# A change to a kernel

A Trainium2 kernel in Tile for eight cores. Each change is traced through the code before it is run; then its result is given, and at the end why.

## The inputs

From the reference program:

~~~python
D_MODEL = 1024
BATCH = 1
SEQ = 512
DEPTH = 1
CHUNK = 64
EPS = 1e-6
A_HEADS = 8
A_DK = 128
A_DV = 256
CONV_W = 4
B_HEADS = 4
B_DK = 256
B_DV = 512
ROPE_BASE = 10000.0
D_FF = 4 * D_MODEL
A_QK = A_HEADS * A_DK
A_V = A_HEADS * A_DV
B_QK = B_HEADS * B_DK
B_V = B_HEADS * B_DV
IN_SIZES = (A_QK, A_QK, A_V, A_V, A_HEADS, A_HEADS, B_QK, B_QK, B_V, B_V, D_MODEL, D_MODEL)
D_IN = sum(IN_SIZES)
kernel_name = "hybrid_gdn_retention_sandwich_block"
_drawn_inputs = setup_float32
def setup_float32(seed: int = 0) -> dict:
    key = jax.random.key(0)
    ks = jax.random.split(key, 16)
    L = DEPTH
    def nrm(k, shape, fan_in):
        return jax.random.normal(k, shape, jnp.float32) * fan_in ** -0.5
    def gain(k, shape):
        return 1.0 + 0.05 * jax.random.normal(k, shape, jnp.float32)
    x = jax.random.normal(ks[0], (BATCH, SEQ, D_MODEL), jnp.float32)
    dt = jnp.exp(jax.random.uniform(ks[8], (L, A_HEADS), jnp.float32,
                                    minval=math.log(1e-3), maxval=math.log(1e-1)))
    dt_bias = dt + jnp.log(-jnp.expm1(-dt))
    a_log = jnp.log(jax.random.uniform(ks[9], (L, A_HEADS), jnp.float32, minval=1.0, maxval=16.0))
    return {
        "x": x,
        "norm_mix_pre": gain(ks[1], (L, D_MODEL)),
        "norm_mix_post": gain(ks[2], (L, D_MODEL)),
        "norm_mlp_pre": gain(ks[3], (L, D_MODEL)),
        "norm_mlp_post": gain(ks[4], (L, D_MODEL)),
        "w_in": nrm(ks[5], (L, D_MODEL, D_IN), D_MODEL),
        "conv_a": nrm(ks[6], (L, CONV_W, 2 * A_QK + A_V), CONV_W),
        "a_log": a_log,
        "dt_bias": dt_bias,
        "norm_a": gain(ks[7], (L, A_DV)),
        "norm_b": gain(ks[10], (L, B_V)),
        "w_br_a": nrm(ks[11], (L, A_V, D_MODEL), A_V),
        "w_br_b": nrm(ks[12], (L, B_V, D_MODEL), B_V),
        "w_out": nrm(ks[13], (L, D_MODEL, D_MODEL), D_MODEL),
        "w_up": nrm(ks[14], (L, D_MODEL, D_FF), D_MODEL),
        "w_down": nrm(ks[15], (L, D_FF, D_MODEL), D_FF),
    }
def setup_float32(seed=0):
    import zlib
    import numpy as np
    out = dict(_drawn_inputs(seed))
    spreads = {}
    factors = {}
    for name, (base, spread) in spreads.items():
        noise = np.random.default_rng([zlib.crc32(name.encode()), seed]).standard_normal(out[name].shape)
        drawn = base * np.exp(spread * noise) if base else spread * noise
        out[name] = __import__('jax').numpy.asarray(drawn.astype(out[name].dtype))
    for name, factor in factors.items():
        out[name] = (out[name] * factor).astype(out[name].dtype)
    return out
def setup_inputs():
    return {k: jnp.asarray(v).astype(jnp.bfloat16) for k, v in setup_float32(0).items()}
~~~

## The kernel

This version passes the check below. Parts that the changes do not touch are left out, as marked.

~~~python
import math
import ml_dtypes
import numpy as np
import concourse.bass as bass
from concourse import mybir
BF = mybir.dt.bfloat16
F32 = mybir.dt.float32
ACT = mybir.ActivationFunctionType
ALU = mybir.AluOpType
GROUP = [list(range(8))]
P = 128
T = 512
D = 1024
KT = 8
EPS = 1e-6
O_QA, O_KA, O_VA, O_ZA, O_BD = 0, 1024, 2048, 4096, 6144
O_QB, O_KB, O_VB, O_GB, O_GA, O_GBB = 6160, 7184, 8208, 10256, 12304, 13328
def input_shard_spec():
    c = ("core_a", "core_b", "hbm")
    return {
        "w_br_a": (None, None, c),
        "w_br_b": (None, None, c),
        "w_up": (None, None, c),
        "w_down": (None, c, None),
    }
# ... lines 26 to 46 left out
def _core_tables():
    tab = np.zeros((8, P, 16 + T), np.float32)
    j = np.arange(P)[:, None]
    i = np.arange(T)[None, :]
    for c in range(8):
        h = c // 2
        lg = math.log1p(-(2.0 ** (-5.0 - h)))
        tab[c, :, c] = 1.0
        tab[c, :, 16:] = np.exp(lg * np.abs(i - j)) * (i // 64 >= j // 64) / 16.0
        tab[c, :, 8 + 2 * h : 10 + 2 * h] = 1.0
    return tab
def kernel(tc, ins, outs):
# ... lines 59 to 74 left out
    ):
        def table(name):
            return tc.keep_in_program_order(nc.scalar.preload_act_table_set(name))
        xin = ap.tile([P, 4, D], BF, name="xin", tag="ysa")
        idt = cp.tile([P, P], BF, name="idt")
        vst = cp.tile([52, P], BF, name="vst")
# ... lines 81 to 88 left out
        adt = cp.tile([P, 2, 8], BF, name="adt")
        core = cp.tile([P, 16 + T], F32, name="core")
# ... lines 91 to 95 left out
        def load_w(name, off, n):
            t = wp.tile([P, KT, n], BF, name=name, tag=name)
            nc.sync.dma_start(out=t[:], in_=win[:, :, bass.ds(off, n)])
            return t
        w_bd = wp.tile([P, KT, 16], BF, name="w_bd")
# ... lines 101 to 107 left out
        bf = cp.tile([P, 9 * P], BF, name="bfc")
# ... lines 109 to 115 left out
        rot = cp.tile([P, 2 * T + P + 64], BF, name="rot")
# ... lines 117 to 122 left out
        w_vb = load_w("w_vb", pid * 256 + O_VB, 256)
        w_za = load_w("w_za", pid * 256 + O_ZA, 256)
        w_ga = load_w("w_ga", pid * 128 + O_GA, 128)
        w_gg = load_w("w_gg", pid * 128 + O_GBB, 128)
        xown = cp.tile([64, D], BF, name="xown")
        for hf in range(2):
            nc.sync.dma_start(out=xown[hf * 32 : hf * 32 + 32, :], in_=ins["x"][0, bass.ds(pid * 32 + hf * 256, 32), :])
        wq = cp.tile([P, 256], BF, name="wq")
        for q in range(4):
            nc.sync.dma_start(out=wq[32 * q : 32 * q + 32, :], in_=ins["norm_mlp_post"][0:1, q * 256 : (q + 1) * 256].broadcast_to([32, 256]))
        def load_rows(name, src, tag):
            t = wp.tile([P, 2, D], BF, name=name, tag=tag)
            nc.sync.dma_start(out=t[:], in_=src.rearrange("(k p) c -> p k c", p=P))
            return t
        def load_cols(src, tag):
            t = wp.tile([P, 8, P], BF, name="w_br", tag=tag)
            nc.sync.dma_start(out=t[:], in_=src.rearrange("(k p) c -> p k c", p=P))
            return [t[:, k, :] for k in range(8)]
        w_brb = load_cols(ins["w_br_b"][0, 0:1024, :], "w_ka") + load_cols(ins["w_br_b"][0, 1024:, :], "w_qa")
        w_bra = wp.tile([P, 16, P], BF, name="w_bra", tag="w_va")
        nc.sync.dma_start(out=w_bra[:], in_=ins["w_br_a"][0].rearrange("(k p) c -> p k c", p=P))
        w_bra = [w_bra[:, k, :] for k in range(16)]
        w_up = []
        for h in range(2):
            t = wp.tile([P, KT, 256], BF, name=f"w_up{h}", tag=("w_gb", "w_za")[h])
            nc.sync.dma_start(out=t[:], in_=ins["w_up"][0, :, h * 256 : (h + 1) * 256].rearrange("(k p) c -> p k c", p=P))
            w_up.append(t)
        w_dn = [load_rows(f"w_dn{h}", ins["w_down"][0, h * 256 : (h + 1) * 256, :], ("w_qk", "w_vb")[h]) for h in range(2)]
        ones_bf = cp.tile([P, P], BF, name="ones_bf")
        nc.vector.memset(ones_bf[:], 1.0)
        ones_f = cp.tile([P, P], F32, name="ones_f")
        nc.vector.memset(ones_f[:], 1.0)
        mhalf = cp.tile([P, 4], F32, name="mhalf")
        nc.vector.memset(mhalf[:], -0.5)
        id4 = ident.unsqueeze(1).broadcast_to([P, 4, P])
        fc = cp.tile([P, 4 * P], F32, name="fc")
        nc.gpsimd.tensor_copy(fc[:, 0 : 2 * P], bf[:, 0 : 2 * P])
        nc.gpsimd.tensor_copy(fc[:, 2 * P : 3 * P], ident)
        nc.gpsimd.tensor_copy(fc[:, 3 * P :], rot[:, 2 * T : 2 * T + P])
        ident_f, blk_f = fc[:, 2 * P : 3 * P], fc[:, 3 * P :]
        incl_f = fc[:, 0:P]
        strict_f = fc[:, P : 2 * P]
        vec = cp.tile([P, 52], F32, name="vec")
# ... lines 166 to 168 left out
        v_na, v_nb = vec[:, 48:50], vec[:, 50:52]
        def rstd(dst, src, n):
            nc.scalar.activation(dst, src, ACT.Ln, bias=EPS, scale=1.0 / n)
            nc.scalar.activation(dst, dst, ACT.Exp, scale=-0.5)
        xnT = ap.tile([P, KT, T], BF, name="xnT", tag="xn")
        xps = {}
        def evac_x(h):
            c = slice(h * 256, h * 256 + 256)
            for jj in (0, 3, 1, 2):
                src = xps[h, jj]
                if jj == 0 or jj == 1 or (h == 1 and jj == 2):
                    nc.vector.tensor_tensor(xnT[:, 2 * jj : 2 * jj + 2, c], src[:], v_mix_pre[:, 2 * jj : 2 * jj + 2].unsqueeze(2).broadcast_to([P, 2, 256]), ALU.mult)
                else:
                    for i in range(2):
                        j = 2 * jj + i
                        nc.scalar.activation(xnT[:, j, c], src[:, i, :], ACT.Copy, scale=v_mix_pre[:, j : j + 1])
        ss = cp.tile([P, 4, 2], F32, name="ss")
        rs = cp.tile([P, 4], F32, name="rs")
        dgx = tp.tile([P, 4, P], BF, name="dgx", tag="l2d")
        junk = [tp.tile([P, D], BF, name="junk", tag="rn") for _ in range(2)]
        def x_square(t):
            nc.scalar.activation(junk[0][:, 0:512], xin[:, t, 0:512], ACT.Square, accum_out=ss[:, t, 0:1])
            nc.vector.scalar_tensor_tensor(junk[1][:, 0:512], xin[:, t, 512:], 1.0, xin[:, t, 512:], ALU.mult, ALU.mult, accum_out=ss[:, t, 1:2])
        def x_add(t):
            nc.vector.tensor_tensor(ss[:, t, 0:1], ss[:, t, 0:1], ss[:, t, 1:2], ALU.add)
            rstd(rs[:, t : t + 1], ss[:, t, 0:1], D)
        def x_tile(t):
            nc.vector.tensor_scalar(dgx[:, t, :], ident, rs[:, t : t + 1], None, ALU.mult)
            for j in range(KT):
                nc.tensor.matmul(xps[t // 2, j // 2][:, j % 2, (t % 2) * P : (t % 2 + 1) * P], xin[:, t, j * P : (j + 1) * P], dgx[:, t, :], start=True, stop=True)
        MANUAL = {mybir.EngineType.Activation, mybir.EngineType.DVE, mybir.EngineType.PE}
        with tc.manual_schedule(engines=MANUAL):
            warm = sm.tile([P, P], F32, name="warm", tag="sm")
            for _ in range(36):
                nc.tensor.matmul(warm[:], ones_bf[:], ones_bf[:], start=True, stop=True)
            v0ps = pj.tile([P, 8], BF, name="v0ps", tag="pj")
# ... lines 205 to 207 left out
            for h in range(2):
                for jj in range(4):
                    late = h == 1 and jj > 0
                    xps[h, jj] = (pj if late else sm).tile([P, 2, 256], F32, name=f"xps{h}{jj}", tag="pj" if late else "sm")
# ... lines 212 to 224 left out
        def g_proj_half(ws, hf, done):
            ps = pj.tile([P, 2, 256], F32, name="ps", tag="pj")
            for i, (w, c0) in enumerate(ws):
                for k in range(KT):
                    nc.tensor.matmul(ps[:, i, :], w[:, k, c0 : c0 + P], xnT[:, k, hf * 256 : hf * 256 + 256], start=(k == 0), stop=(k == KT - 1))
                    if k == 3 or (k == 7 and i == 0):
                        yield
            done(ps[:].rearrange("p a b -> p (a b)"))
            yield
        def g_proj(w, c0, done):
            ps = pj.tile([P, T], F32, name="ps", tag="pj")
            for k in range(KT):
                nc.tensor.matmul(ps[:], w[:, k, c0 : c0 + P], xnT[:, k, :], start=(k == 0), stop=(k == KT - 1))
                if k in (1, 3, 5):
                    yield
            done(ps)
            yield
        clock = [0, 0]
        queue = []
        def defer(n, fn):
            clock[1] += 1
            queue.append((clock[0] + n, clock[1], fn))
        def flush():
            while True:
                due = sorted(q for q in queue if q[0] <= clock[0])
                if not due:
                    break
                queue.remove(due[0])
                due[0][2]()
        def pump(n):
            for _ in range(n):
                flush()
                next(fill, None)
                clock[0] += 1
        def conv_taps(taps, eng):
            dg = tp.tile([P, 4, P], BF, name="cdg")
            for j in range(4):
                eng.tensor_scalar(dg[:, j, :], ident, taps[:, j : j + 1], None, ALU.mult)
            return dg
        def evac_raw(ps):
            raw = tp.tile([P, T + 4], BF, name="rawb")
            nc.vector.memset(raw[:, 0:4], 0.0)
            nc.scalar.copy(raw[:, 4:], ps[:])
            return raw
        def g_conv(raw, dg):
            acc = pj.tile([P, T], F32, name="ps", tag="pj")
            for j in range(4):
                nc.tensor.matmul(acc[:], dg[:, j, :], raw[:, j + 1 : j + 1 + T], start=(j == 0), stop=(j == 3))
                if j == 1:
                    yield
            e = tp.tile([P, T], F32, name="sil_e")
            nc.scalar.activation(e[:], acc[:], ACT.Tanh, scale=0.5)
            return acc, e
        def pool_conv(ps, w):
            acc = tp.tile([P, T], F32, name="vacc")
            tap = ap.tile([P, 3, T], BF, name="vtap")
            for j in range(3):
                nc.scalar.activation(tap[:, j, :], ps[:], ACT.Copy, scale=w[:, j : j + 1])
            nc.scalar.activation(acc[:], ps[:], ACT.Copy, scale=w[:, 3:4])
            for j in range(3):
                nc.gpsimd.tensor_tensor(acc[:, 3 - j :], acc[:, 3 - j :], tap[:, j, : T - 3 + j], ALU.add)
            return acc
        def tanh_half(acc):
            e = tp.tile([P, T], F32, name="sil_e")
            nc.scalar.activation(e[:], acc[:], ACT.Tanh, scale=0.5)
            return e
        def silu2(dst, acc, e):
            nc.vector.scalar_tensor_tensor(dst, e[:], 1.0, acc[:], ALU.add, ALU.mult)
        def l2_sq(src2):
            sq = tp.tile([P, T], BF, name="sq")
            nc.scalar.activation(sq[:], src2, ACT.Square, scale=0.5)
            return sq
        def l2_sum(sq):
            ps = sm.tile([P, 4], F32, name="l2s", tag="sm")
            for n in range(4):
                nc.tensor.matmul(ps[:, n : n + 1], sq[:, n * P : (n + 1) * P], ones_bf[:, 0:1], start=True, stop=True)
            r = tp.tile([P, 4], F32, name="l2r")
            nc.vector.tensor_scalar(r[:], ps[:], EPS, None, ALU.add)
            r2 = tp.tile([P, 4], F32, name="l2r2")
            nc.gpsimd.tensor_tensor(r2[:], r[:], mhalf[:], ALU.pow)
            return r2
        def l2_diag(r2, scale):
            dg = tp.tile([P, 4, P], BF, name="l2d")
            for n in range(4):
                nc.vector.tensor_scalar(dg[:, n, :], ident, r2[:, n : n + 1], 0.5 * scale, ALU.mult, ALU.mult)
            return dg
        def l2_mul(dst, src2, dg):
            pb = sm.tile([P, T], F32, name="l2b", tag="sm")
            nc.tensor.matmul(pb[:], ones_bf[:], dg[:].rearrange("p a b -> p (a b)"), start=True, stop=True)
            nc.vector.tensor_tensor(dst, src2, pb[:], ALU.mult)
        kT = ap.tile([P, T], BF, name="kT")
        qT = ap.tile([P, T], BF, name="qT")
        kc = ap.tile([P, T], BF, name="kc", tag="kc")
        qc = ap.tile([P, T], BF, name="qc", tag="qc")
        vT = ap.tile([P, 2, T], BF, name="vT")
        qe = ap.tile([P, T], BF, name="qe")
        at = ap.tile([P, 4, P], BF, name="at")
        vbe = ap.tile([P, 4, 256], BF, name="vbe")
        vb = ap.tile([P, 4, 256], BF, name="vb")
        gsB = ap.tile([P, 2, 2, 256], BF, name="gsB")
        gsA = ap.tile([P, 2, T], BF, name="gsA")
        gate = ap.tile([P, 2, 2, 256], BF, name="gate")
        og = ap.tile([P, 4, 2, P], F32, name="og")
        sqa = ap.tile([P, 4, 2, P], BF, name="sqa")
        xo = ap.tile([P, KT, 64], F32, name="xo")
        xw = ap.tile([P, KT, 64], F32, name="xw")
        dT = ap.tile([P, 4, P], F32, name="dT", tag="dT")
        eT = ap.tile([P, T], F32, name="eT", tag="eT")
        hbeta = ap.tile([P, 4], F32, name="hbeta")
        ha = ap.tile([P, 2, 2, 256], BF, name="ha")
        hb = ap.tile([P, 2, 2, 256], BF, name="hb")
        hnab = cp.tile([P, 4], F32, name="hnab")
        def collective(stream, dst, src, **kw):
            with tc.collective(replica_groups=GROUP, shared_outs=[dst], sems=1, stream=stream) as cc:
                (recv,) = cc.sems
                inc = cc.remote_dma_broadcast_einops(dst, src, remote_sem=recv, **kw)
                cc.wait_inc(recv, inc, acquire=[dst])
        def filler():
            box = {}
            def gate_silu(dst):
                def fin(ps):
                    e = tp.tile([P, T], F32, name="sil_e")
                    nc.scalar.activation(e[:], ps[:], ACT.Tanh, scale=0.5)
                    def post():
                        silu2(dst, ps, e)
                    defer(2, post)
                return fin
            def conv_v(h):
                def fin(ps):
                    acc = pool_conv(ps, c_v[h])
                    box[h] = acc
                return fin
            def silu_v(h):
                box[2 + h] = tanh_half(box[h])
                defer(1, lambda: silu2(vT[:, h, :], box[h], box[2 + h]))
            def vals(hf):
                for t in (2 * hf, 2 * hf + 1):
                    ps = pj.tile([P, 256], F32, name="psv", tag="pj")
                    for k in range(KT):
                        nc.tensor.matmul(ps[:], xnT[:, k, t * P : (t + 1) * P], w_vb[:, k, :], start=(k == 0), stop=(k == KT - 1))
                        if k == 3:
                            yield
                    nc.scalar.copy(vb[:, t, :], ps[:])
                    yield
            pT = {}
            def scores(hf):
                q1 = hf * 256 + 256
                for u in range(hf + 1):
                    ps = pj.tile([P, 2, 256], F32, name="ps", tag="pj")
                    ts = [(t, max(hf * 256, t * P)) for t in (2 * u, 2 * u + 1)]
                    for t, q0 in ts:
                        for k in range(2):
                            nc.tensor.matmul(ps[:, t - 2 * u, 0 : q1 - q0], kq[:, 1, k, t * P : (t + 1) * P], kq[:, 0, k, q0:q1], start=(k == 0), stop=(k == 1))
                    for t, q0 in ts:
                        pt = ap.tile([P, 256], BF, name=f"pT{hf}{t}")
                        nc.vector.tensor_tensor(pt[:, 0 : q1 - q0], ps[:, t - 2 * u, 0 : q1 - q0], mask[:, q0 - t * P : q1 - t * P], ALU.mult)
                        pT[hf, t] = pt
                    yield
            def attend(hf):
                q1 = hf * 256 + 256
                ps = pj.tile([P, 2, 256], F32, name="ps", tag="pj")
                for h in range(2):
                    for t in range(2 * hf + 2):
                        q0 = max(hf * 256, t * P)
                        nc.tensor.matmul(ps[:, h, q0 - hf * 256 :], vb[:, t, h * P : (h + 1) * P], pT[hf, t][:, 0 : q1 - q0], start=(t == 0), stop=(t == 2 * hf + 1), skip_group_check=True)
                sq = tp.tile([P, 2, 256], BF, name="sq")
                nc.scalar.activation(sq[:], ps[:], ACT.Square)
                for h in range(2):
                    nc.vector.scalar_tensor_tensor(hb[:, hf, h, :], ps[:, h, :], hnab[:, 2 + h : 3 + h], gsB[:, hf, h, :], ALU.mult, ALU.mult)
                ssb_s = ap.tile([P, 2], F32, name=f"ssb_s{hf}")
                ssb_r = ap.tile([P, 8, 2], F32, name=f"ssb_r{hf}")
                def sums():
                    ssb = sm.tile([P, 2], F32, name="ssb", tag="sm")
                    for n in range(2):
                        for h in range(2):
                            nc.tensor.matmul(ssb[:, n : n + 1], sq[:, h, n * P : (n + 1) * P], ones_bf[:, 0:1], start=(h == 0), stop=(h == 1))
                    nc.vector.tensor_copy(ssb_s[:], ssb[:])
                    collective(f"s{hf}", ssb_r[:], ssb_s[:], repeat="R p f -> S p R f")
                def rb_sum():
                    m = ap.tile([P, 2, 8], F32, name="ssb_m")
                    nc.vector.tensor_tensor(m[:], ssb_r[:].rearrange("p r n -> p n r"), pairm.unsqueeze(1).broadcast_to([P, 2, 8]), ALU.mult)
                    sb = ap.tile([P, 2], F32, name="ssb_p")
                    nc.vector.tensor_reduce(sb[:], m[:], mybir.AxisListType.X, ALU.add)
                    box["rb", hf] = pow_rstd(sb[:], 512.0, 2)
                def rb_mul():
                    pb = row_bcast(box["rbd", hf], 2)
                    nc.vector.tensor_tensor(hb[:, hf], hb[:, hf], pb[:, 0:256].unsqueeze(1).broadcast_to([P, 2, 256]), ALU.mult)
                    land["b", hf] = gathered("b", hf, hb)
                def diag():
                    box["rbd", hf] = row_diag(box["rb", hf], 2)
                if hf == 0:
                    for n, fn in ((2, sums), (6, rb_sum), (9, diag), (10, rb_mul)):
                        defer(n, fn)
                else:
                    b1_steps.extend((sums, rb_sum, diag, rb_mul))
                yield
            def gates(hf):
                def fin(ps):
                    e = tanh_half(ps)
                    if hf == 1:
                        table("natural_log_exp_and_others")
                    defer(2, lambda: nc.vector.tensor_scalar(gate[:, hf].rearrange("p g t -> p (g t)"), e[:], 0.5, 0.5, ALU.mult, ALU.add))
                return g_proj_half([(w_ga, 0), (w_gg, 0)], hf, fin)
            def gate_b(hf):
                return g_proj_half([(w_gb, 0), (w_gb, P)], hf, gate_silu(gsB[:, hf].rearrange("p h t -> p (h t)")))
            rr = [tp.tile([P, T], BF, name=f"r{i}") for i in range(2)]
            for i in range(2):
                yield from g_proj(w_qk, i * P, lambda ps, i=i: nc.scalar.copy(rr[i][:], ps[:]))
            qk = ap.tile([P, 2, T], BF, name="qk")
            def rotary(i):
                m0, m1, op = ((cos, sin, ALU.subtract), (sin, cos, ALU.add))[i]
                a = tp.tile([P, T], BF, name="ra")
                b = tp.tile([P, T], BF, name="rb")
                nc.vector.tensor_tensor(a[:], rr[0][:], m0, ALU.mult)
                nc.vector.tensor_tensor(b[:], rr[1][:], m1, ALU.mult)
                nc.vector.tensor_tensor(qk[:, i, :], a[:], b[:], op)
            def gather(i):
                collective(f"qk{i}", qk_r[i][:], qk[:, i, :], repeat="R p f -> S p R f")
                nc.sync.dma_start(out=kq[:, :, i, :], in_=qk_r[i][:, bass.ds(head * 2, 2), :])
                if i == 1:
                    w_out.append(wp.tile([P, KT, D], BF, name="w_out"))
                    for h in range(2):
                        nc.sync.dma_start(out=w_out[0][:, 4 * h : 4 * h + 4, :], in_=ins["w_out"][0, 512 * h : 512 * h + 512, :].rearrange("(k p) c -> p k c", p=P))
            defer(1, lambda: (rotary(0), gather(0)))
            defer(3, lambda: (rotary(1), gather(1)))
            yield from g_proj(w_qa, 0, lambda ps: box.update(q=evac_raw(ps)))
            yield from g_proj(w_va, 0, conv_v(0))
            acc, e = yield from g_conv(box["q"], taps["q"])
            defer(2, lambda: silu2(qc[:], acc, e))
            defer(3, lambda: box.update(sq=l2_sq(qc[:])))
            defer(5, lambda: box.update(r2=l2_sum(box["sq"])))
            defer(8, lambda: box.update(dg=l2_diag(box["r2"], 128.0**-0.5)))
            defer(10, lambda: (l2_mul(qT[:], qc[:], box["dg"]), done.add("qT")))
            yield
            defer(2, lambda: silu_v(0))
            yield from g_proj(w_va, P, conv_v(1))
            defer(9, lambda: silu_v(1))
            yield from gate_b(0)
            yield from vals(0)
            yield from scores(0)
            yield from attend(0)
            yield from g_proj(w_za, 0, gate_silu(gsA[:, 0, :]))
            yield from g_proj(w_za, P, gate_silu(gsA[:, 1, :]))
            vtps = sm.tile([P, 4, 256], BF, name="vtps", tag="sm")
            for n in range(4):
                for h in range(2):
                    nc.tensor.transpose(vtps[:, n, h * P : (h + 1) * P], vT[:, h, n * P : (n + 1) * P], ident)
            for u in range(2):
                for n in range(2 * u, 2 * u + 2):
                    if n % 2:
                        nc.scalar.activation(vbe[:, n, :], vtps[:, n, :], ACT.Copy, scale=hbeta[:, n : n + 1])
                    else:
                        nc.vector.tensor_scalar(vbe[:, n, :], vtps[:, n, :], hbeta[:, n : n + 1], None, ALU.mult)
                yield
            done.add("vbe")
            assert "qT" in done and "kT" in done
            aps = sm.tile([P, 4, P], F32, name="aps", tag="sm")
            for n in range(4):
                nc.tensor.matmul(aps[:, n, :], kT[:, n * P : (n + 1) * P], qT[:, n * P : (n + 1) * P], start=True, stop=True)
            nc.vector.tensor_tensor(at[:], aps[:], dT[:], ALU.mult)
            defer(1, lambda: (nc.vector.tensor_tensor(qe[:], qT[:], eT[:], ALU.mult), done.add("at")))
            yield
            def residual():
                xo_ps = sm.tile([P, KT, 64], F32, name="xo_ps", tag="sm")
                for j in range(KT):
                    nc.tensor.matmul(xo_ps[:, j, :], xown[:, j * P : (j + 1) * P], ident[0:64, 0:64], start=True, stop=True)
                nc.vector.tensor_copy(xo[:], xo_ps[:])
                nc.gpsimd.tensor_tensor(xw[:], xo[:], v_mlp_pre.unsqueeze(2).broadcast_to([P, KT, 64]), ALU.mult)
                yield
            yield from gates(0)
            yield from residual()
            yield from gate_b(1)
            table("natural_log_exp_and_others")
            yield from scores(1)
            yield from vals(1)
            yield from attend(1)
            yield from gates(1)
            done.add("end")
            while True:
                yield
        def pow_rstd(src, n, width):
            v = tp.tile([P, 4], F32, name="pw")
            nc.vector.tensor_scalar(v[:, 0:width], src, 1.0 / n, EPS, ALU.mult, ALU.add)
            w = tp.tile([P, 4], F32, name="pw2")
            nc.gpsimd.tensor_tensor(w[:, 0:width], v[:, 0:width], mhalf[:, 0:width], ALU.pow)
            return w
        def row_diag(w, width):
            dg = tp.tile([P, 4, P], BF, name="l2d")
            for n in range(width):
                nc.vector.tensor_scalar(dg[:, n, :], ident, w[:, n : n + 1], None, ALU.mult)
            return dg
        def row_bcast(dg, width):
            pb = sm.tile([P, T], F32, name="l2b", tag="sm")
            nc.tensor.matmul(pb[:, 0 : width * P], ones_bf[:], dg[:, 0:width, :], start=True, stop=True)
            return pb
        def gathered(nm, hf, src):
            dst = ap.tile([P, 8, 2, 256], BF, name=f"{nm}r{hf}", tag=("ysa", "qkr0", "ysb", "qkr1")[2 * (nm == "b") + hf])
            collective(f"{nm}{hf}", dst[:].rearrange("p r k t -> p r (k t)"), src[:, hf].rearrange("p k t -> p (k t)"), repeat="R p f -> S p R f")
            return dst
        def chain():
            v1ps = sm.tile([P, 52], BF, name="v1ps", tag="sm")
            nc.tensor.transpose(v1ps[:], vst[:], ident[0:52, 0:52])
            kps = pj.tile([P, T], F32, name="ps", tag="pj")
# ... lines 528 to 531 left out
            hs = ap.tile([P, 4], F32, name="hs")
            tmp8 = ap.tile([P, 2, 8], F32, name="tmp8")
            nc.vector.tensor_tensor(tmp8[:], adt[:], sel.unsqueeze(1).broadcast_to([P, 2, 8]), ALU.mult)
            nc.vector.tensor_reduce(hs[:, 0:2], tmp8[:], mybir.AxisListType.X, ALU.add)
            taps["q"] = conv_taps(c_q, nc.vector)
            nc.vector.tensor_scalar(hnab[:], vec[:, 48:52], 0.5, None, ALU.mult)
            raw = evac_raw(kps)
            bd = ap.tile([P, 4, 16], F32, name="bd")
            bps_ = pj.tile([P, 4, 16], F32, name="bps_", tag="pj")
# ... lines 541 to 544 left out
            bdm = ap.tile([P, 4, 2, 8], F32, name="bdm")
            bsel = ap.tile([P, 4, 2], F32, name="bsel")
            nc.vector.tensor_tensor(
                bdm[:], bd[:].rearrange("p t (a h) -> p t a h", a=2),
                sel.unsqueeze(1).unsqueeze(1).broadcast_to([P, 4, 2, 8]), ALU.mult)
            nc.vector.tensor_reduce(bsel[:], bdm[:], mybir.AxisListType.X, ALU.add)
            zz = ap.tile([P, 4], F32, name="zz")
            nc.vector.tensor_scalar(zz[:], bsel[:, :, 1], hs[:, 1:2], None, ALU.add)
            za_ = ap.tile([P, 4], F32, name="za_")
            nc.vector.scalar_tensor_tensor(za_[:], zz[:], -1.0, zz[:], ALU.mult, ALU.max)
            nc.scalar.activation(hs[:, 2:3], hs[:, 0:1], ACT.Exp)
            th = ap.tile([P, 4], F32, name="th")
            nc.scalar.activation(th[:], bsel[:, :, 0], ACT.Exp, scale=-1.0)
            nc.scalar.activation(za_[:], za_[:], ACT.Exp, scale=-1.0)
            nc.scalar.activation(za_[:], za_[:], ACT.Ln, bias=1.0)
            yield 1
            c1 = g_conv(raw, taps["k"])
            next(c1)
            beta = ap.tile([P, 4], F32, name="beta")
            nc.vector.tensor_scalar(th[:], th[:], 1.0, None, ALU.add)
            nc.vector.reciprocal(beta[:], th[:])
            nc.vector.tensor_scalar(hbeta[:], beta[:], 0.5, None, ALU.mult)
            dB = ap.tile([P, 4, P], BF, name="dB")
            for n in range(4):
                nc.gpsimd.tensor_scalar(dB[:, n, :], ident, beta[:, n : n + 1], None, ALU.mult)
            try:
                next(c1)
            except StopIteration as stop_:
                acck, ek = stop_.value
            g = ap.tile([P, 4], F32, name="g")
            nc.vector.scalar_tensor_tensor(g[:], zz[:], 0.0, za_[:], ALU.max, ALU.add)
            nc.vector.tensor_scalar(g[:], g[:], hs[:, 2:3], -1.0, ALU.mult, ALU.mult)
            gS = ap.tile([P, 4, P], F32, name="gS", tag="gS")
# ... lines 578 to 582 left out
            gps = sm.tile([P, 12], F32, name="gps", tag="sm")
# ... lines 584 to 586 left out
            ge = ap.tile([P, 12], F32, name="ge")
            nc.scalar.activation(ge[:], gps[:], ACT.Exp)
            dps = sm.tile([P, 4, P], F32, name="dps", tag="sm")
# ... lines 590 to 594 left out
            bge = ap.tile([P, 4], F32, name="bge")
            nc.vector.tensor_tensor(bge[:], ge[:, 0:4], beta[:], ALU.mult)
            nc.vector.tensor_tensor(dT[:], dT[:], incl_bf.unsqueeze(1).broadcast_to([P, 4, P]), ALU.mult)
            bps = sm.tile([P, 4, P], F32, name="bps", tag="sm")
            nc.tensor.matmul(bps[:], ones_bf[:], dB[:], start=True, stop=True)
            eps_ = sm.tile([P, 4, P], F32, name="eps_", tag="sm")
# ... lines 601 to 605 left out
            dTb = ap.tile([P, 4, P], F32, name="dTb", tag="dTb")
            nc.vector.tensor_tensor(dTb[:], dT[:], bps[:], ALU.mult)
            yield 1
            l2_mul(kT[:], kc[:], dgk)
            done.add("kT")
            yield 2
            kkps = sm.tile([P, 4, P], F32, name="kkps", tag="sm")
            for n in range(4):
                nc.tensor.matmul(kkps[:, n, :], kT[:, n * P : (n + 1) * P], kT[:, n * P : (n + 1) * P], start=True, stop=True)
            N = ap.tile([P, 4, P], BF, name="N")
            nc.vector.tensor_tensor(N[:], kkps[:], dTb[:], ALU.mult)
            Ns = [ap.tile([P, 4, P], BF, name=f"N{i}") for i in range(7)]
            def mask_level(i):
                nc.vector.tensor_tensor(Ns[i][:], N[:], lvl[i].unsqueeze(1).broadcast_to([P, 4, P]), ALU.mult)
            ktps = sm.tile([P, 4, P], BF, name="ktps", tag="sm")
            for n in range(4):
                nc.tensor.transpose(ktps[:, n, :], kT[:, n * P : (n + 1) * P], ident)
            kd = ap.tile([P, 4, P], BF, name="kd")
            kbe = ap.tile([P, 4, P], BF, name="kbe")
            for i in range(4):
                mask_level(i)
            def decayed(n):
                nc.scalar.activation(kd[:, n, :], ktps[:, n, :], ACT.Copy, scale=ge[:, 4 + n : 5 + n])
                nc.scalar.activation(kbe[:, n, :], ktps[:, n, :], ACT.Copy, scale=bge[:, n : n + 1])
            yield 2
            def mm4(ps, lhs, rhs):
                for n in range(4):
                    nc.tensor.matmul(ps[:, n, :], lhs[:, n, :], rhs[:, n, :], start=True, stop=True)
            X = tp.tile([P, 4, P], BF, name="X")
            XT = tp.tile([P, 4, P], BF, name="XT")
            yps = sm.tile([P, 4, P], F32, name="yps", tag="sm")
            for n in range(4):
                nc.tensor.matmul(yps[:, n, :], Ns[0][:, n, :], ident, start=True, stop=True)
            nc.vector.scalar_tensor_tensor(XT[:], Ns[0][:], -1.0, id4, ALU.mult, ALU.add)
            nc.vector.scalar_tensor_tensor(X[:], yps[:], -1.0, id4, ALU.mult, ALU.add)
            yield 2
            for i in range(1, 7):
                yps = sm.tile([P, 4, P], F32, name="yps", tag="sm")
                mm4(yps, Ns[i], X)
                W = tp.tile([P, 4, P], BF, name="W")
                nc.vector.scalar_tensor_tensor(W[:], yps[:], -1.0, id4, ALU.mult, ALU.add)
                yield 2
                if i < 6:
                    xps_ = sm.tile([P, 4, P], F32, name="xps_", tag="sm")
                    mm4(xps_, XT, W)
                    X = tp.tile([P, 4, P], BF, name="X")
                    nc.scalar.copy(X[:], xps_[:])
                xtps = sm.tile([P, 4, P], F32, name="xtps", tag="sm")
                mm4(xtps, W, XT)
                XT = tp.tile([P, 4, P], BF, name="XT")
                nc.scalar.copy(XT[:], xtps[:])
                if i + 3 in (4, 5, 6):
                    mask_level(i + 3)
                if 2 <= i <= 5:
                    decayed(i - 2)
                yield 2
            wps = sm.tile([P, 4, P], F32, name="wps", tag="sm")
            for n in range(4):
                nc.tensor.matmul(wps[:, n, :], kbe[:, n, :], XT[:, n, :], start=True, stop=True)
            wT = ap.tile([P, 4, P], BF, name="wT")
            nc.scalar.mul(wT[:], wps[:], -1.0)
            yield "vbe"
            S = None
            for n in range(4):
                c = slice(n * P, (n + 1) * P)
                vn_ps = sm.tile([P, 256], F32, name="vn_ps", tag="sm")
                nc.tensor.matmul(vn_ps[:], XT[:, n, :], vbe[:, n, :], start=True, stop=(S is None))
                if S is not None:
                    nc.tensor.matmul(vn_ps[:], wT[:, n, :], S[:], start=False, stop=True)
                vn = tp.tile([P, 256], BF, name="vn")
                (nc.scalar.copy if n else nc.vector.tensor_copy)(vn[:], vn_ps[:])
                yield 1
                Sn = None
                if n < 3:
                    s_ps = sm.tile([P, 256], F32, name="s_ps", tag="sm")
                    nc.tensor.matmul(s_ps[:], kd[:, n, :], vn[:], start=True, stop=True)
                    Sn = tp.tile([P, 256], BF, name="S")
                    if S is None:
                        nc.vector.tensor_copy(Sn[:], s_ps[:])
                    else:
                        nc.vector.scalar_tensor_tensor(Sn[:], S[:], ge[:, 8 + n : 9 + n], s_ps[:], ALU.mult, ALU.add)
                o_ps = sm.tile([P, 2, P], F32, name="o_ps", tag="sm")
                for h in range(2):
# ... lines 689 to 691 left out
                for h in range(2):
                    nc.vector.scalar_tensor_tensor(og[:, n, h, :], o_ps[:, h, :], hnab[:, h : h + 1], gsA[:, h, c], ALU.mult, ALU.mult)
                nc.scalar.activation(sqa[:, n], o_ps[:], ACT.Square)
                S = Sn
                yield 2
                if n % 2 == 1:
                    hf = n // 2
                    ssa = sm.tile([P, 2], F32, name="ssa", tag="sm")
# ... lines 700 to 703 left out
                    if hf == 0:
                        defer(3, lambda: a_out(0))
            yield 3
            a_out(1)
        def a_out(hf):
            dg = row_diag(box[hf], 2)
            defer(1, lambda: a_out2(hf, dg))
        def a_out2(hf, dg):
            n = 2 * hf
            pb = row_bcast(dg, 2)
            nc.vector.tensor_tensor(
                ha[:, hf].rearrange("p h (m t) -> p m h t", m=2), og[:, n : n + 2],
                pb[:, 0:256].rearrange("p (m t) -> p m t", m=2).unsqueeze(2).broadcast_to([P, 2, 2, P]), ALU.mult)
            land["a", hf] = gathered("a", hf, ha)
            done.add(f"a{hf}")
        qk_r = [ap.tile([P, 8, T], BF, name=f"qk_r{i}", tag=f"qkr{i}") for i in range(2)]
        kq = ap.tile([P, 2, 2, T], BF, name="kq")
        box = {}
        land = {}
        w_out = []
        b1_steps = []
        done = set()
        taps = {}
        fill = filler()
        with tc.manual_schedule(engines=MANUAL):
            for n in chain():
                if isinstance(n, str):
                    while n not in done:
                        pump(1)
                else:
                    pump(n)
            while not {"a0"} <= done:
                pump(1)
        x1 = ap.tile([P, KT, 64], F32, name="x1", tag="dTb")
        x1t = ap.tile([P, 2, 256], F32, name="x1t", tag="eT")
        hr = [ap.tile([P, 8, KT, 32], BF, name=f"hr{i}", tag=("og", "kq")[i]) for i in range(2)]
        ln2 = ap.tile([P, 2], F32, name="ln2")
        s22 = ap.tile([P, 2], F32, name="s22")
        def bc(w):
            return w.unsqueeze(2).broadcast_to([P, KT, 32])
        def mid(hf):
            ts = slice(hf * 32, hf * 32 + 32)
            mg = []
            for nm in ("ba", "ab")[hf]:
                g_, w, src = (0, w_bra, land["a", hf]) if nm == "a" else (1, w_brb, land["b", hf])
                ps = pj.tile([P, 256], F32, name="ps", tag="pj")
                for k in range(16):
# ... lines 751 to 753 left out
                m = tp.tile([P, 256], F32, name=f"mg{g_}", tag=f"r{g_}")
                nc.vector.tensor_tensor(m[:], ps[:], gate[:, hf, g_, :], ALU.mult)
                mg.append(m)
                if len(mg) == 1:
                    yield
            ml = tp.tile([P, 256], BF, name="ml", tag="vn")
            nc.vector.tensor_tensor(ml[:], mg[0][:], mg[1][:], ALU.add)
            mm = ap.tile([P, KT, 32], BF, name=f"mm{hf}")
            collective(f"m{hf}", mm[:], ml[:].rearrange("p (s t) -> p s t", s=8), rearrange="R p S f -> S p R f")
            yield
            mps = sm.tile([P, KT, 32], F32, name="mps", tag="sm")
            for j in range(KT):
                if j == 4:
                    yield
                for k in range(KT):
                    nc.tensor.matmul(mps[:, j, :], w_out[0][:, k, j * P : (j + 1) * P], mm[:, k, :], start=(k == 0), stop=(k == KT - 1))
            sq = tp.tile([P, KT, 32], BF, name="nsq", tag="XT")
            nc.scalar.activation(sq[:], mps[:], ACT.Square)
            t1 = tp.tile([P, KT, 32], F32, name="nt1", tag="ra")
            nc.vector.tensor_tensor(t1[:], mps[:], bc(v_mix_post), ALU.mult)
            t2 = tp.tile([P, KT, 32], F32, name="nt2", tag="rb")
            nc.vector.tensor_tensor(t2[:], t1[:], bc(v_mlp_pre), ALU.mult)
            yield
            nps = sm.tile([P, 32], F32, name="nps", tag="sm")
            for j in range(KT):
                nc.tensor.matmul(nps[:], ones_bf[:], sq[:, j, :], start=(j == 0), stop=(j == KT - 1))
            rr = tp.tile([P, 32], F32, name="nr")
            rstd(rr[:], nps[:], D)
            rb = rr[:].unsqueeze(1).broadcast_to([P, KT, 32])
            t3 = tp.tile([P, KT, 32], F32, name="nt3", tag="l2d")
            nc.vector.tensor_tensor(t3[:], t2[:], rb, ALU.mult)
            hx = tp.tile([P, KT, 32], BF, name="hx", tag="W")
            nc.vector.tensor_tensor(hx[:], t3[:], xw[:, :, ts], ALU.add)
            collective(f"h{hf}", hr[hf][:].rearrange("p r j t -> p r (j t)"), hx[:].rearrange("p j t -> p (j t)"), repeat="R p f -> S p R f")
            yield
            nc.vector.tensor_tensor(t1[:], t1[:], rb, ALU.mult)
            nc.vector.tensor_tensor(x1[:, :, ts], t1[:], xo[:, :, ts], ALU.add)
            yield
        def token_major(hf):
            ts = slice(hf * 32, hf * 32 + 32)
            ps = sm.tile([P, 256], F32, name="xtp", tag="sm")
# ... lines 795 to 798 left out
            s1 = tp.tile([P, 1], F32, name="s1")
            junk = tp.tile([P, 256], BF, name="junk2", tag="vn")
            nc.scalar.activation(junk[:], ps[:], ACT.Square, accum_out=s1[:])
            yield
            tot = sm.tile([P, 1], F32, name="tot", tag="sm")
            nc.tensor.matmul(tot[:], blk_f, s1[:], start=True, stop=True)
            nc.scalar.activation(ln2[:, hf : hf + 1], tot[:], ACT.Ln, bias=EPS, scale=1.0 / D)
            nc.scalar.activation(s22[:, hf : hf + 1], ln2[:, hf : hf + 1], ACT.Exp, scale=-2.0)
            nc.vector.tensor_scalar(s22[:, hf : hf + 1], s22[:, hf : hf + 1], 1.0 / D, None, ALU.mult)
            nc.vector.tensor_scalar(ln2[:, hf : hf + 1], ln2[:, hf : hf + 1], -1.0, None, ALU.mult)
            yield
        ysf = ap.tile([P, 2, 2, D], BF, name="ysf", tag="ysa")
        yrf = ap.tile([P, 2, 2, D], BF, name="yrf", tag="ysb")
        def mlp(hf):
            ff = []
            for f in range(0, 4, 2):
                ps = pj.tile([P, 2, 256], F32, name="ps", tag="pj")
# ... lines 816 to 822 left out
                rl = tp.tile([P, 2, 256], F32, name="rl", tag="sil_e")
                for i in range(2):
                    nc.vector.tensor_scalar(rl[:, i, :], ps[:, i, :], 0.0, None, ALU.max)
                    t = ap.tile([P, 2, P], BF, name=f"ff{hf}{f + i}", tag=f"N{f + i}" if hf == 0 else f"N{(f + i + 4) if f + i < 3 else str()}")
                    nc.scalar.activation(
                        t[:].rearrange("p b (s t) -> p s b t", s=8), rl[:, i, :].rearrange("p (s b t) -> p s b t", s=8, b=2), ACT.Square)
                    ff.append(t)
            yield
            for b in range(2):
                pss = [pj.tile([P, 512], F32, name="ps", tag="pj") for _ in range(2)]
# ... lines 833 to 836 left out
                for ch in range(2):
                    o = ysf[:, hf, b, ch * 512 : ch * 512 + 512]
                    (nc.vector.tensor_copy if ch == 0 else nc.scalar.copy)(o, pss[ch][:])
                collective(f"f{hf}{b}", yrf[:, hf, b], ysf[:, hf, b], rearrange="R (S t) f -> S (R t) f")
                yield
        or_ = ap.tile([P, 2, 8, 256], BF, name="or_", tag="xn")
        def final(hf):
            ps = sm.tile([P, 256], F32, name="fps", tag="sm")
# ... lines 845 to 847 left out
            s1 = tp.tile([P, 1], F32, name="s1")
            junk = tp.tile([P, 256], BF, name="junk2", tag="vn")
            nc.scalar.activation(junk[:], ps[:], ACT.Square, accum_out=s1[:])
            t1 = tp.tile([P, 256], F32, name="ft1", tag="cdg")
            nc.vector.tensor_tensor(t1[:], ps[:], wq[:], ALU.mult)
            yield
            tot = sm.tile([P, 1], F32, name="tot", tag="sm")
            nc.tensor.matmul(tot[:], blk_f, s1[:], start=True, stop=True)
            sr = tp.tile([P, 1], F32, name="sr")
            nc.scalar.activation(sr[:], tot[:], ACT.Ln, bias=EPS, scale=s22[:, hf : hf + 1])
            nc.scalar.activation(sr[:], sr[:], ACT.Exp, bias=ln2[:, hf : hf + 1], scale=-0.5)
            os_ = tp.tile([P, 256], BF, name="os_", tag="S")
# ... lines 860 to 867 left out
        def keep_warm(n):
            ps = sm.tile([P, T], F32, name="warm2", tag="sm")
            for _ in range(n):
                nc.tensor.matmul(ps[:], ident, w_out[0][:, 0, 0:T], start=True, stop=True)
            return iter([0])
# ... lines 873 to 887 left out
~~~

## The check

Each version is built for the chip and then run in the instruction-level simulator with its race detector on. The run must end, and the outputs must be finite and agree with the reference within bounds. A version can fail by a data race, a semaphore race, a deadlock, NaN or inf, wrong values, a read of memory that it has not written, or a refusal by the build. The simulator fills memory that was never written with NaN and refuses most reads of bytes that still belong to an earlier tile. Tile gives a tile its slot at its first write; tiles of one tag take their slots in the order in which the code first writes them, while other ready work may be reordered; a deadlock over slots is found when the kernel is built.

## Change 1, to the kernel above

~~~diff
--- before.py
+++ after.py
@@ -278,11 +278,12 @@
         def pool_conv(ps, w):
             acc = tp.tile([P, T], F32, name="vacc")
             tap = ap.tile([P, 3, T], BF, name="vtap")
+            nc.scalar.activation(acc[:], ps[:], ACT.Copy, scale=w[:, 3:4])
+            def add(j):
+                nc.scalar.activation(tap[:, j, :], ps[:], ACT.Copy, scale=w[:, j : j + 1])
+                nc.gpsimd.tensor_tensor(acc[:, 3 - j :], acc[:, 3 - j :], tap[:, j, : T - 3 + j], ALU.add)
             for j in range(3):
-                nc.scalar.activation(tap[:, j, :], ps[:], ACT.Copy, scale=w[:, j : j + 1])
-            nc.scalar.activation(acc[:], ps[:], ACT.Copy, scale=w[:, 3:4])
-            for j in range(3):
-                nc.gpsimd.tensor_tensor(acc[:, 3 - j :], acc[:, 3 - j :], tap[:, j, : T - 3 + j], ALU.add)
+                defer(1 + j, lambda j=j: add(j))
             return acc
         def tanh_half(acc):
             e = tp.tile([P, T], F32, name="sil_e")
@@ -341,12 +342,13 @@
                 cc.wait_inc(recv, inc, acquire=[dst])
         def filler():
             box = {}
-            def gate_silu(dst):
+            def gate_silu(dst, mark="gs"):
                 def fin(ps):
                     e = tp.tile([P, T], F32, name="sil_e")
                     nc.scalar.activation(e[:], ps[:], ACT.Tanh, scale=0.5)
                     def post():
                         silu2(dst, ps, e)
+                        done.add(mark)
                     defer(2, post)
                 return fin
             def conv_v(h):
@@ -413,7 +415,7 @@
                 def diag():
                     box["rbd", hf] = row_diag(box["rb", hf], 2)
                 if hf == 0:
-                    for n, fn in ((2, sums), (6, rb_sum), (9, diag), (10, rb_mul)):
+                    for n, fn in ((3, sums), (8, rb_sum), (10, diag), (11, rb_mul)):
                         defer(n, fn)
                 else:
                     b1_steps.extend((sums, rb_sum, diag, rb_mul))
@@ -435,16 +437,16 @@
                 m0, m1, op = ((cos, sin, ALU.subtract), (sin, cos, ALU.add))[i]
                 a = tp.tile([P, T], BF, name="ra")
                 b = tp.tile([P, T], BF, name="rb")
-                nc.vector.tensor_tensor(a[:], rr[0][:], m0, ALU.mult)
+                nc.gpsimd.tensor_tensor(a[:], rr[0][:], m0, ALU.mult)
                 nc.vector.tensor_tensor(b[:], rr[1][:], m1, ALU.mult)
                 nc.vector.tensor_tensor(qk[:, i, :], a[:], b[:], op)
             def gather(i):
                 collective(f"qk{i}", qk_r[i][:], qk[:, i, :], repeat="R p f -> S p R f")
                 nc.sync.dma_start(out=kq[:, :, i, :], in_=qk_r[i][:, bass.ds(head * 2, 2), :])
-                if i == 1:
-                    w_out.append(wp.tile([P, KT, D], BF, name="w_out"))
-                    for h in range(2):
-                        nc.sync.dma_start(out=w_out[0][:, 4 * h : 4 * h + 4, :], in_=ins["w_out"][0, 512 * h : 512 * h + 512, :].rearrange("(k p) c -> p k c", p=P))
+            def load_out():
+                w_out.append(wp.tile([P, KT, D], BF, name="w_out"))
+                for h in range(2):
+                    nc.sync.dma_start(out=w_out[0][:, 4 * h : 4 * h + 4, :], in_=ins["w_out"][0, 512 * h : 512 * h + 512, :].rearrange("(k p) c -> p k c", p=P))
             defer(1, lambda: (rotary(0), gather(0)))
             defer(3, lambda: (rotary(1), gather(1)))
             yield from g_proj(w_qa, 0, lambda ps: box.update(q=evac_raw(ps)))
@@ -456,15 +458,15 @@
             defer(8, lambda: box.update(dg=l2_diag(box["r2"], 128.0**-0.5)))
             defer(10, lambda: (l2_mul(qT[:], qc[:], box["dg"]), done.add("qT")))
             yield
-            defer(2, lambda: silu_v(0))
+            defer(3, lambda: silu_v(0))
             yield from g_proj(w_va, P, conv_v(1))
-            defer(9, lambda: silu_v(1))
+            defer(10, lambda: silu_v(1))
             yield from gate_b(0)
             yield from vals(0)
             yield from scores(0)
+            load_out()
             yield from attend(0)
             yield from g_proj(w_za, 0, gate_silu(gsA[:, 0, :]))
-            yield from g_proj(w_za, P, gate_silu(gsA[:, 1, :]))
             vtps = sm.tile([P, 4, 256], BF, name="vtps", tag="sm")
             for n in range(4):
                 for h in range(2):
@@ -484,6 +486,7 @@
             nc.vector.tensor_tensor(at[:], aps[:], dT[:], ALU.mult)
             defer(1, lambda: (nc.vector.tensor_tensor(qe[:], qT[:], eT[:], ALU.mult), done.add("at")))
             yield
+            yield from g_proj(w_za, P, gate_silu(gsA[:, 1, :], "gsA"))
             def residual():
                 xo_ps = sm.tile([P, KT, 64], F32, name="xo_ps", tag="sm")
                 for j in range(KT):
@@ -622,8 +625,7 @@
                 nc.tensor.transpose(ktps[:, n, :], kT[:, n * P : (n + 1) * P], ident)
             kd = ap.tile([P, 4, P], BF, name="kd")
             kbe = ap.tile([P, 4, P], BF, name="kbe")
-            for i in range(4):
-                mask_level(i)
+            mask_level(0)
             def decayed(n):
                 nc.scalar.activation(kd[:, n, :], ktps[:, n, :], ACT.Copy, scale=ge[:, 4 + n : 5 + n])
                 nc.scalar.activation(kbe[:, n, :], ktps[:, n, :], ACT.Copy, scale=bge[:, n : n + 1])
@@ -636,7 +638,8 @@
             yps = sm.tile([P, 4, P], F32, name="yps", tag="sm")
             for n in range(4):
                 nc.tensor.matmul(yps[:, n, :], Ns[0][:, n, :], ident, start=True, stop=True)
-            nc.vector.scalar_tensor_tensor(XT[:], Ns[0][:], -1.0, id4, ALU.mult, ALU.add)
+            nc.vector.tensor_tensor(XT[:], id4, Ns[0][:], ALU.subtract)
+            mask_level(1)
             nc.vector.scalar_tensor_tensor(X[:], yps[:], -1.0, id4, ALU.mult, ALU.add)
             yield 2
             for i in range(1, 7):
@@ -654,8 +657,8 @@
                 mm4(xtps, W, XT)
                 XT = tp.tile([P, 4, P], BF, name="XT")
                 nc.scalar.copy(XT[:], xtps[:])
-                if i + 3 in (4, 5, 6):
-                    mask_level(i + 3)
+                if i < 6:
+                    mask_level(i + 1)
                 if 2 <= i <= 5:
                     decayed(i - 2)
                 yield 2
@@ -674,7 +677,7 @@
                     nc.tensor.matmul(vn_ps[:], wT[:, n, :], S[:], start=False, stop=True)
                 vn = tp.tile([P, 256], BF, name="vn")
                 (nc.scalar.copy if n else nc.vector.tensor_copy)(vn[:], vn_ps[:])
-                yield 1
+                yield 1 if n else "gsA"
                 Sn = None
                 if n < 3:
                     s_ps = sm.tile([P, 256], F32, name="s_ps", tag="sm")
~~~

### Trace

1. Hunks in order.
 - `pool_conv`: the `acc` copy goes first; each tap copy and Pool add is deferred by 1, 2, 3 ticks, so `ps` (tag `pj`) is held longer. Touches `vacc`, `vtap`.
 - `gate_silu`: new `mark`, added to `done` after `silu2`.
 - `attend(0)` delays: 2, 6, 9, 10 become 3, 8, 10, 11.
 - `rotary`: the first product moves to Pool. `load_out` takes the `w_out` load out of `gather(1)` and runs after `scores(0)`.
 - `silu_v` delays: 2 to 3, 9 to 10. The second `w_za` projection moves after `aps`/`at`.
 - `mask_level` is spread over the loop; the `XT` start becomes a subtract.
 - The first yield in the state loop becomes `"gsA"`.

2. Clock of the filler. `pump` runs `flush()`, then one `next(fill)`, then the tick. `g_proj` takes four ticks, with `done(ps)` in the fourth. Two `w_qk` projections fill ticks 0–7, `w_qa` 8–11, `w_va` first half 12–15. `pool_conv` for h=0 is therefore called at tick 15, and its adds run in the flushes of 16, 17, 18.
 Tick 16 starts `g_conv`, tick 17 ends it and queues the q steps: `silu2(qc)` at 19, `qT` at 27. Tick 18 queues `silu_v(0)` for 21 and starts the second `w_va` projection (18–21). The second `pool_conv` is called at 21, its adds at 22, 23, 24. Tick 22 queues `silu_v(1)` for 32.

3. Does `silu_v` read `acc` before the adds are issued? For h=0 the last add is at 18 and `tanh_half(box[0])` at 21; for h=1, 24 and 32. The sum order j=0,1,2 on top of `acc` is unchanged, and `lambda j=j: add(j)` binds j. Each `tap[:, j, :]` is written just before the Pool add that reads it; these are tracked tile accesses, so Tile orders ACT to Pool. The other slices of `tap` are disjoint.

4. Can the longer hold on `ps` starve `pj`? The depth is in left-out lines; `xps` puts three simultaneous tiles in `pj`, so at least three slots exist. First `w_va` tile: ticks 12 to 18 flush. `g_conv` accumulator: 16 to 19. Second `w_va` tile: first write in tick 18 after that tick's flush, so after the last read of the first. Second `w_va` tile: 18 to 24 flush; `gate_b(0)` tile: 22 to 27 (`done` at 25, post at 27); `psv` from 26. At most three by any count, normally two. The chain's own `pj` tiles come from its opening.

5. Can `vacc` deadlock? The second `acc` is now written first in tick 21's `next(fill)`, while `silu2(vT[:, 0, :], box[0], ...)` runs only in tick 22's flush; formerly that read came at 21, before it. With one slot, ACT would wait for a DVE instruction standing later in the order, perhaps behind chain work that needs ACT. Does `tp` have two slots? `junk` makes two `tp` tiles with tag `rn` and both are used alternately per x tile. `Sn` is written by an instruction that reads the previous `S`, both `tp` tag `S`, which no single slot could serve. No `tile()` call passes its own depth. So `vacc` has two slots and two tiles ever.
 `vtap` in `ap` may have one slot: the second tile's first write at tick 22 waits for the Pool add issued at 18, which depends only on earlier ACT work. No cycle.

6. `sil_e` lifetimes: q 17–19, v0 21–22, gate_b 25–27, v1 32–33, first za 35–37, second za 42–44. They never overlap beyond two. `sq`: the q one ends at tick 22; the one of `attend(0)` (tick 31) is read by `sums` at 34. `l2d`: q from 25 to 27, then `diag` at 41 and `rb_mul` at 42. Nothing exceeds two slots in the printed order.

7. `rotary` on Pool: `rr[0]` is an SBUF bf16 tile filled by `nc.scalar.copy`. `cos`, `sin` are defined in left-out lines, apparently from `rot`, which is SBUF. The Trainium skill says GPSIMD has no PSUM access; no operand printed here is PSUM. The DVE combine reads `a` through a tracked dependency. A second `a` in the same slot would wait for an earlier DVE read, so no cycle arises.

8. `load_out` runs at tick 31, when the filler resumes after the single yield of `scores(0)` (tick 30). `w_out[0]` is read in `mid` and `keep_warm`, both called after the manual block. The block itself ends only once `"a0"` is done, which follows the `"gsA"` wait at 44, so the list is filled. The tile is `w_out`'s own, with the same size as before, and both halves of its eight rows are loaded.

9. Values before the transposes. `attend(0)` is tick 31, first `w_za` 32–35, `vtps` at 36 where it was 40. `silu_v(1)` fires at 32 and its `silu2(vT[:, 1, :])` at 33, so both halves are written before 36. The `vbe` copies run at 36 and 37; `done.add("vbe")` and the assert come at 38.
 `"qT"` was added at 27. `"kT"` is added by the chain after one printed `yield 1`, a hidden part, and another `yield 1`. The previous bound was 42 and now is 38; the hidden yields would have to sum to about 36 to trip the assert. After `kT` the chain takes 2+2+2 and six rounds of 4, about 30 ticks, before it asks for `"vbe"`; that design suggests `kT` near ten. The exact number is in left-out lines.
 `dT` and `eT` are computed by the chain before `kT` is added, so `at` and `qe` have producers.

10. The moved `w_za` projection runs 39–42, its post at 44 writes `gsA[:, 1, :]` and adds `"gsA"`. Is the first reader after that? For n=0 the chain yields `"gsA"` before the block with `gsA[:, h, c]`, and the driver's `while n not in done: pump(1)` holds it. The mark for the first half is `"gs"` (post at 37), so it cannot release the wait early. `qe` is queued for 39, also before 44. The old one-tick yield is replaced by a wait that includes it. `done` is the kernel-level set, made before the filler first runs; the parameter named `done` belongs only to `g_proj` and `g_proj_half`. `yield 1 if n else "gsA"` parses as one conditional value. During the wait `vn_ps` has already been copied, so the chain holds no `sm` slot that the filler needs.
 The Tanh of this projection still precedes the preload of `natural_log_exp_and_others` in the filler.

11. `mask_level`: `Ns[0]` is written before `yps` and `XT`; `Ns[1]` before the loop. Iteration 1 reads `Ns[1]` and writes `Ns[2]`; iteration 3 reads `Ns[3]` and writes `Ns[4]`; iteration 5 writes `Ns[6]`; iteration 6 reads it and writes none, by `if i < 6`. All seven are written before their reads. `id4 - Ns[0]` equals the former `-Ns[0] + id4`, with shape [128, 4, 128] in bf16 on both sides and SBUF operands on DVE.

12. `attend(0)` delays: `sums` 34, `rb_sum` 39, `diag` 41, `rb_mul` 42, in dependency order; `box["rb", 0]` exists before `diag`. `vtps` (36–37) overlaps short-lived `sm` tiles of the chain such as `xtps` or `wps`; `sm` carries five at once in `xps`, so this fits.

13. Weighing: no fault follows from the printed lines. The riskiest new access is the read of `gsA[:, 1, :]` in the state loop, closed by `yield 1 if n else "gsA"`; next are the two live `vacc` tiles, closed by the two-slot evidence of `S` and `rn`. The remainder of doubt is the hidden tick of `kT` and the tail loop. The forecast is that the version will pass.

Verdict before the run: it passes the check (chance of passing: 86 in 100).

### Result

The version passed the check.

## Why change 1 passed

A near version read memory that it had not written, or went out of bounds:

~~~text
concourse.bass_interp.WorkerFailure: Worker process crashed during simulation: 1 (exit code 1), 2 (exit code 1), 3 (exit code 1), 4 (exit code 1), 5 (exit code 1), 6 (exit code 1), 8 (exit code 1)
Worker 1 raised RuntimeError: Attempt to read data for sbuf tensor gsA_404 (id: 53) accessed memory that's uninitialized
(The other workers' errors are in this exception's `raised`, and on stderr.)
~~~

From that version to this one:

~~~diff
--- before.py
+++ after.py
@@ -343,5 +343,5 @@
         def filler():
             box = {}
-            def gate_silu(dst):
+            def gate_silu(dst, mark="gs"):
                 def fin(ps):
                     e = tp.tile([P, T], F32, name="sil_e")
@@ -349,4 +349,5 @@
                     def post():
                         silu2(dst, ps, e)
+                        done.add(mark)
                     defer(2, post)
                 return fin
@@ -486,5 +487,5 @@
             defer(1, lambda: (nc.vector.tensor_tensor(qe[:], qT[:], eT[:], ALU.mult), done.add("at")))
             yield
-            yield from g_proj(w_za, P, gate_silu(gsA[:, 1, :]))
+            yield from g_proj(w_za, P, gate_silu(gsA[:, 1, :], "gsA"))
             def residual():
                 xo_ps = sm.tile([P, KT, 64], F32, name="xo_ps", tag="sm")
@@ -677,5 +678,5 @@
                 vn = tp.tile([P, 256], BF, name="vn")
                 (nc.scalar.copy if n else nc.vector.tensor_copy)(vn[:], vn_ps[:])
-                yield 1
+                yield 1 if n else "gsA"
                 Sn = None
                 if n < 3:
~~~

The order of emission decides this case. Tile derives a read's waits from accesses already emitted, so a read emitted before its producer does not wait for it and sees unwritten bytes. Tile records the accesses to each tile as the code emits them, and the message fits that rule.

The easiest place to break is `gsA[:, h, c]` in the state loop. The change moves the second `w_za` projection behind `done.add("vbe")`. Its four filler ticks are 39 to 42, and `silu2` writes `gsA[:, 1, :]` in the flush of tick 44. The chain, however, passes its `"vbe"` wait once tick 38 has run.

In the near version a plain `yield 1` follows the first `vn`. If the chain is already waiting at `"vbe"`, the first read of `gsA` for h=1 is emitted right after tick 39, five ticks before the write. The message says just this: "Attempt to read data for sbuf tensor gsA_404" that is "uninitialized". It does not name the half; by the printed ticks it can only be the second, because the first half's `silu2` comes at tick 37, before the `"vbe"` mark of tick 38 for which the chain waits.

In the passing version `post` runs `done.add(mark)` only after `silu2`, and only the second projection passes `"gsA"`. `yield 1 if n else "gsA"` makes the driver pump until that mark exists. The first half's mark is `"gs"`, so it cannot release the wait early.

On a chip. No chip run of this version is shown, and a pass in the simulator leaves that open.

The trace in hindsight. Step 10 decided it, and step 13 named the same access as the riskiest. 

The recount agrees: adds at 16 to 18 and 22 to 24, `vtps` at 36, `"vbe"` at 38, the second post at 44.

Several points rested on left-out lines. Step 9 guessed when `"kT"` is added; the pass shows that the assert holds, and the near failure suggests that the hidden yields sum to at most about 11, well under the 36 estimated to trip it. Step 5 inferred two `tp` slots, and steps 4 and 12 inferred the PSUM depths; the clean build settles that no slot deadlock arises. Step 7 left `cos` and `sin` unseen.

To carry over. When a producer in a filler generator is moved behind the mark that releases its consumer, count the ticks to its deferred write and check that the consumer waits on a mark set after that very write.
